# A change to a kernel

A Trainium2 kernel in raw Bass. Each change is traced through the code before it is run; then its result is given, and at the end why.

## The inputs

From the reference program:

~~~python
D_MODEL = 1024
BATCH = 1
SEQ = 1024
DEPTH = 1
D_MIX = D_MODEL
D_POOL = D_MIX // 2
D_LRU = D_MIX - D_POOL
POOL_WINDOWS = (2, 4, 8, 16)
N_POOL_GROUPS = len(POOL_WINDOWS)
POOL_GROUP_WIDTH = D_POOL // N_POOL_GROUPS
LRU_HEADS = 8
LRU_BLOCK = D_LRU // LRU_HEADS
CONV_WIDTH = 4
LRU_C = 8.0
D_FF = 4 * D_MODEL
PLE_DIM = 256
RMS_EPS = 1e-6
D_IN_PROJ = D_POOL + D_LRU + D_LRU
MIX_WIDTH = D_MODEL
ATTN_WIDTH = MIX_WIDTH // 2
SSM_WIDTH = MIX_WIDTH - ATTN_WIDTH
HEAD_DIM = 64
N_HEADS = ATTN_WIDTH // HEAD_DIM
DILATED_BRANCHES = ((128, 1), (512, 4), (2048, 16))
BLOCK = 128
SSM_GROUP = 16
N_SSM_GROUPS = SSM_WIDTH // SSM_GROUP
STATE_DIM = 64
D_FF_2 = 2816
IN_WIDTH = 3 * ATTN_WIDTH + SSM_WIDTH
NORM_EPS = 1e-6
DT_MIN = 1e-3
DT_MAX = 1e-1
_drawn_inputs = setup_inputs
def setup_inputs(seed=0):
    out = dict(first_inputs(seed))
    for name, value in second_inputs(seed + 1).items():
        if name != "x":
            out[name + "_2"] = value
    return out
def setup_inputs(seed=0):
    import zlib
    import numpy as np
    out = dict(_drawn_inputs(seed))
    spreads = {}
    factors = {'pool_b': 5.984,
     'conv_b': 5.14,
     'gate_a_b': 62.697,
     'gate_x_b': 43.799,
     'norm_ple_g': 8.0,
     'b_ple_gate': 64.0,
     'a_re_2': 200.0,
     'b_glu_2': 25.201,
     'ffn2_post_g_2': 3.535,
     'a_im_2': 35.368,
     'log_dt_2': 42.384,
     'b_re_2': 48.152,
     'b_im_2': 49.736,
     'c_re_2': 48.632,
     'c_im_2': 49.256}
    for name, (base, spread) in spreads.items():
        noise = np.random.default_rng([zlib.crc32(name.encode()), seed]).standard_normal(out[name].shape)
        drawn = base * np.exp(spread * noise) if base else spread * noise
        out[name] = __import__('jax').numpy.asarray(drawn.astype(out[name].dtype))
    for name, factor in factors.items():
        out[name] = (out[name] * factor).astype(out[name].dtype)
    return out
~~~

## The kernel

This version passes the check below. Parts that the changes do not touch are left out, as marked.

~~~python
import concourse.bass as bass
from concourse import mybir
from contextlib import ExitStack
import math
P = 128
S = 1024
D = 1024
NT = S // P
KD = D // P
HALF = 512
UNIT = 1024
EPS = 1e-6
# ... lines 13 to 17 left out
N_HEADS = 8
# ... lines 19 to 34 left out
def program(nc, x, p, stream, cols, rows, gate_mats, pool_mats, inv_count, ssm_g, ssm_bc, x_mid, out):
# ... lines 36 to 41 left out
    with ctx:
        def at(name, offset, shape, dt=f32):
            return nc.alloc_sbuf_tensor_at(name, [P] + shape, dt, offset=SBUF_BASE + offset)
        def sem(name):
            return ctx.enter_context(nc.semaphore(name))
        KB = 1024
        OFF_A, OFF_B, OFF_ACC, OFF_XN = 0, 64 * KB, 128 * KB, 160 * KB
# ... lines 49 to 60 left out
        ps = ctx.enter_context(nc.psum_tensor("ps", [P, 8, HALF], f32))
# ... lines 62 to 76 left out
        dve_chain = sem("dve_chain")
        act_chain = sem("act_chain")
        chained = {"dve": 0, "act": 0}
        def link_dve(dve, ins):
            chained["dve"] += 1
            ins.then_inc(dve_chain, 1)
            dve.wait_ge(dve_chain, chained["dve"])
# ... lines 84 to 101 left out
        def take(user, counts):
            kind = type(user).__name__.lower()
            user.base.update({s: taken.get((kind, s), 0) for s in counts})
            for s, total in counts.items():
                if (kind, s) not in shared:
                    shared[kind, s] = sem(f"{kind}_{s}")
                user.sem[s] = shared[kind, s]
                taken[kind, s] = taken.get((kind, s), 0) + total
        class Norm:
            def __init__(self, gain, Z, acc_ready, post=None, residual=False, final=False):
# ... lines 112 to 116 left out
                if not final:
                    take(self, dict(sq=NT, rms=NT, rinv=NT, xn=NT, tr=2 * KD, hi=2 * KD, lo=2 * KD))
# ... lines 119 to 121 left out
        def post_act(act, N, t):
            act.wait_ge(*N.acc_ready(t))
            nc.scalar.activation(junk[:, :], acc[:, t, :], ACT.Square,
                                 accum_out=ss_post[:, t:t + 1]).then_inc(N.sem["psq"], 1)
            act.wait_ge(*N.at("psq", t + 1))
            nc.scalar.activation(rms_post[:, t:t + 1], ss_post[:, t:t + 1], ACT.Sqrt,
                                 bias=eps, scale=1.0 / D).then_inc(N.sem["prms"], 1)
# ... lines 129 to 137 left out
        def post_add_dve(dve, N, t):
# ... lines 139 to 141 left out
            nc.vector.scalar_tensor_tensor(out=a, in0=a, scalar=N.factor, in1=N.old(t), op0=ALU.mult,
                                           op1=ALU.add).then_inc(N.sem["res"], 1)
# ... lines 144 to 147 left out
        def pre_act(act, N, t):
# ... lines 149 to 152 left out
            nc.scalar.activation(junk[:, :], acc[:, t, :], ACT.Square,
                                 accum_out=ss_pre[:, t:t + 1]).then_inc(N.sem["sq"], 1)
            act.wait_ge(*N.at("sq", t + 1))
            nc.scalar.activation(rms_pre[:, t:t + 1], ss_pre[:, t:t + 1], ACT.Sqrt,
                                 bias=eps, scale=1.0 / D).then_inc(N.sem["rms"], 1)
# ... lines 158 to 163 left out
        def split_act(act, N, hf, ds=range(KD)):
            for d in ds:
                act.wait_ge(*N.at("tr", 8 * hf + d + 1))
                nc.scalar.activation(N.Z[:, d, 0, hf * HALF:(hf + 1) * HALF], ps[:, 6 + d % 2, :], ACT.Copy,
                                     scale=c_(N.gain, d)).then_inc(N.sem["hi"], 1)
# ... lines 169 to 199 left out
        def norm_pe_step(pe, N, hf, d):
# ... lines 201 to 207 left out
            last.then_inc(N.sem["tr"], 1)
# ... lines 209 to 228 left out
        sc = at("sc", OFF_B + 32 * KB, [8, S])
        UL, XB, R, I, T, AA, Q = (sc[:, i, :] for i in range(7))
        scx = at("scx", OFF_XN, [4, S])
        UP, W1, W2 = (scx[:, i, :] for i in range(3))
        G = [sc[:, 7, :], scx[:, 3, :]]
        Y = at("ystage", OFF_ACC, [8, S])
# ... lines 235 to 286 left out
        def out_of(m, half):
            kind = UNITS1[m][0]
            nth = sum(1 for k, _ in UNITS1[:m] if k == kind)
# ... lines 290 to 292 left out
        def lru_act(act, j):
            for kind in range(2):
                for half in range(2):
                    n = 4 * j + 2 * kind + half
                    act.wait_ge(gates_done, n + 1)
                    nc.scalar.activation((R, I)[kind][:, half * HALF:(half + 1) * HALF], ps[:, 4 + n % 2, :],
                                         ACT.Sigmoid, bias=c_(("gate_a_b", "gate_x_b")[kind], j)).then_inc(sig_done, 1)
# ... lines 300 to 302 left out
            nc.scalar.activation(AA, R, ACT.Exp, scale=c_neg[:, j:j + 1]).then_inc(ex_done, 1)
            nc.scalar.activation(T, R, ACT.Tanh, scale=c_pos[:, j:j + 1]).then_inc(th_done, 1)
            act.wait_ge(q_ready, j + 1)
            nc.scalar.activation(T, Q, ACT.Sqrt).then_inc(sq_done, 1)
        def act_mix1(act):
# ... lines 308 to 316 left out
            nc.scalar.activation(lr[1], lr[0], ACT.Exp, scale=-1.0).then_inc(cpos_ready, 1)
# ... lines 318 to 339 left out
        def dve_mix1(dve):
# ... lines 341 to 350 left out
            nc.vector.tensor_scalar(lr[2], L, -1.0, None, ALU.mult).then_inc(dve_chain, 1)
            chained["dve"] += 1
            dve.wait_ge(dve_chain, chained["dve"])
# ... lines 354 to 356 left out
            link_dve(dve, nc.vector.tensor_scalar(s_, e, 2.0, None, ALU.add))
# ... lines 358 to 360 left out
            link_dve(dve, nc.vector.tensor_scalar(sm, s2, 1.0 / 17, 1.0 / 15, ALU.mult, ALU.add))
            for n in (13, 11, 9, 7, 5, 3, 1):
                link_dve(dve, nc.vector.tensor_tensor(sm, sm, s2, ALU.mult))
                link_dve(dve, nc.vector.tensor_scalar(sm, sm, 1.0 / n, None, ALU.add))
            link_dve(dve, nc.vector.tensor_tensor(sm, sm, s_, ALU.mult))
            link_dve(dve, nc.vector.tensor_scalar(lr[2], lr[2], 0.0, LRU_C, ALU.max, ALU.mult))
            link_dve(dve, nc.vector.scalar_tensor_tensor(out=c_pos, in0=sm, scalar=2 * LRU_C, in1=lr[2],
                                                         op0=ALU.mult, op1=ALU.add))
            nc.vector.tensor_scalar(c_neg, c_pos, -1.0, None, ALU.mult).then_inc(cpos_ready, 1)
            def pool_out(i):
                for half in range(2):
                    dve.wait_ge(poolmm_done, 2 * i + half + 1)
                    nc.vector.tensor_scalar(Y[:, 3 - i, half * HALF:(half + 1) * HALF], ps[:, 4 + half, :],
                                            c_("pool_b", 3 - i), c_("pool_scale", 3 - i), ALU.add,
                                            ALU.mult).then_inc(pool_evac, 1)
            def convolve(j):
# ... lines 377 to 380 left out
                link_dve(dve, nc.vector.tensor_scalar(XB, UL, w(3), c_("conv_b", j), ALU.mult, ALU.add))
                for sh in range(1, 4):
                    ins = nc.vector.scalar_tensor_tensor(out=XB[:, sh:], in0=UL[:, :S - sh], scalar=w(3 - sh),
                                                         in1=XB[:, sh:], op0=ALU.mult, op1=ALU.add)
# ... lines 385 to 388 left out
            def window_means(i):
# ... lines 390 to 395 left out
                for step in range(j + 1):
                    dst = bufs[step % 2]
                    link_dve(dve, nc.vector.tensor_copy(dst[:, 0:width], src[:, 0:width]))
                    link_dve(dve, nc.vector.tensor_tensor(dst[:, width:], src[:, width:], src[:, :S - width], ALU.add))
# ... lines 400 to 405 left out
            def recur(j):
# ... lines 407 to 412 left out
                nc.vector.scalar_tensor_tensor(out=Q, in0=Q, scalar=1.0, in1=T, op0=ALU.add,
# ... lines 414 to 417 left out
                link_dve(dve, nc.vector.tensor_tensor_scan(R, AA, I, 0.0, ALU.mult, ALU.add))
# ... lines 419 to 447 left out
        def wide_pe(pe, W, ready, norm, order=tuple(range(KD)), banks=6):
            def part(half, t, i, first, last):
                k = order[i]
                slot = W.slots[4 * half + k // 2]
                return products(ps[:, (NT * half + t) % banks, :],
                                lambda h: W.acts[:, k, h, t * P:(t + 1) * P],
                                lambda h: slot[:, h, (k % 2) * HALF:(k % 2 + 1) * HALF], first, last)
            for i in range(KD):
                ready(i)
                pe.wait_ge(unit_ready, W.n0 + order[i] // 2 + 1)
                for t in range(banks):
                    ins = part(0, t, i, i == 0, i == KD - 1)
                    if i == KD - 1:
                        ins.then_inc(W.done, 1)
            for g in range(banks, 2 * NT):
                half, t = divmod(g, NT)
                if t == 0:
                    pe.wait_ge(unit_ready, W.n0 + 4 * half + 4)
                pe.wait_ge(W.evac_of, g - banks + 1)
# ... lines 467 to 472 left out
                last.then_inc(W.done, 1)
        def wide_hi(act, W, us):
            for u in us:
                make_hi(act, W.n0 + u, W.slots[u], W.before(u), (W.n0 + u) % 2)
        def wide_lo(dve, W, us):
            for u in us:
                make_lo(dve, W.n0 + u, W.slots[u], (W.n0 + u) % 2)
# ... lines 480 to 483 left out
        def dve_out1(dve, hooks):
            for g in range(2 * NT):
                half, t = divmod(g, NT)
                dve.wait_ge(w_out.done, g + 1)
                dve.wait_ge(old_rows[g % 4], 16 * (g // 4 + 1))
                nc.vector.tensor_tensor(acc[:, t, half * HALF:(half + 1) * HALF], ps[:, g % 6, :], rold[:, g % 4, :],
                                        ALU.add).then_inc(res1, 1)
                hooks.get(g - NT, lambda: None)()
        class Feed:
            def __init__(self, n, gated, Z, W, first_unit, before, add_first):
                self.n, self.gated, self.Z, self.W, self.n0 = n, gated, Z, W, first_unit
# ... lines 495 to 524 left out
            def down_slot(self, c, f):
                last = isinstance(c, int) and c == self.n - 1
                return self.W[:, f if last else 2 + f]
        def h_slot(F, par, f):
            return F.W[:, 4 + 2 * par + f]
# ... lines 530 to 535 left out
        def feed_up_pe(pe, F, c, par, norm=None):
            for g in range(2 * F.nU):
# ... lines 538 to 558 left out
                tall_group(pe, F.Z, F.W[:, j % 2], KD, half, up_bank(c, j, half), each).then_inc(F.sem["up"], 1)
# ... lines 560 to 624 left out
        def conversions(F, c, j):
# ... lines 626 to 628 left out
            if j == F.nU - 2 and not first:
                for f in range(2):
                    free = None if isinstance(c, int) and c == 1 else F.at("dn", NT * (c - 1))
                    todo.append((n, F.W[:, 2 + f], free))
                    n = n + 1
            if not (last and j >= F.nU - 2):
                todo.append((n, F.W[:, j % 2], F.at("up", 2 * F.nU * c + up_place(F, c, j, 1) + 1)))
            elif last and j == F.nU - 1:
                for f in range(2):
                    todo.append((F.last_n - 2 + f, F.W[:, f], F.at("up", 2 * F.nU * F.n)))
# ... lines 639 to 654 left out
        def feed_dve_down(dve, F, c, hooks={}, tiles=range(NT), after=None, since=NT):
            n = NT * c if after is None else after
            for i, t in enumerate(tiles):
# ... lines 658 to 662 left out
                else:
                    if not (isinstance(c, int) and c == 0):
                        dve.wait_ge(*F.at("de", n + i - since + 1))
                    nc.vector.tensor_tensor(acc[:, t, :], acc[:, t, :], src, ALU.add).then_inc(F.sem["de"], 1)
# ... lines 667 to 706 left out
        def first_hi(act, F):
            for u in range(2):
                make_hi(act, F.n0 + u, F.W[:, u], F.before, (F.n0 + u) % 2)
        def first_lo(dve, F):
            for u in range(2):
                make_lo(dve, F.n0 + u, F.W[:, u], (F.n0 + u) % 2)
# ... lines 713 to 723 left out
        def ple_units():
            units = [(U_PLE + u, B[:, 4 + u], mlp.at("dn", mlp_all - 4)) for u in range(2)]
            for half in range(2):
                for u in range(4):
                    free = (mlp.at("dn", mlp_all - 4) if u < 2 else mlp.at("dn", mlp_all)) if half == 0 else (ple_done, NT)
                    units.append((U_PLE + 2 + 4 * half + u, B[:, PLE_SLOTS[u]], free))
# ... lines 730 to 740 left out
        def ple_pe(pe, norm_next):
            def p_transposes(q):
                kp, half = divmod(q, 2)
# ... lines 744 to 749 left out
            for g in range(2 * NT):
                half, t = divmod(g, NT)
# ... lines 752 to 788 left out
        def ple_act_p(act):
            for q in range(4):
                kp, half = divmod(q, 2)
# ... lines 792 to 796 left out
        def ple_dve_p(dve):
            for q in range(4):
                kp, half = divmod(q, 2)
# ... lines 800 to 807 left out
        def ple_dve(dve, hooks):
            def bias(g):
                half, t = divmod(g, NT)
# ... lines 811 to 813 left out
                nc.vector.tensor_tensor(vtmp[:, g % 2, :], ps[:, 2 * (g % 3), :],
                                        gb[:, 0, half * HALF:(half + 1) * HALF], ALU.add).then_inc(ple_v, 1)
# ... lines 816 to 818 left out
            bias(0)
            for g in range(2 * NT):
                half, t = divmod(g, NT)
                if g + 1 < 2 * NT and g not in late:
                    bias(g + 1)
# ... lines 824 to 829 left out
                nc.vector.tensor_tensor(acc[:, t, half * HALF:(half + 1) * HALF],
                                        acc[:, t, half * HALF:(half + 1) * HALF], vtmp[:, 2 + g % 2, :],
                                        ALU.add).then_inc(ple_res, 1)
# ... lines 833 to 835 left out
                if g in late:
                    bias(g + 1)
# ... lines 838 to 854 left out
        QK = at("qk", OFF_ACC, [8, S])
# ... lines 856 to 915 left out
        def proj_act(act):
            for n, (m, half) in enumerate(QK_ORDER):
# ... lines 918 to 921 left out
                nc.scalar.activation(QK[:, m, half * HALF:(half + 1) * HALF], ps[:, n % 4, :],
                                     ACT.Copy, scale=HEAD_DIM ** -0.5 if m < 4 else 1.0).then_inc(qk_out, 1)
# ... lines 924 to 954 left out
        G32 = slice(0, N_GROUPS)
# ... lines 956 to 972 left out
        wr, wi, th, kk_, r_, _, s2_, cm1, e1, inv, x0, x1 = gt[:12]
        def ssm_params_act(act):
            act.wait_ge(g_in, 16)
            nc.scalar.activation(dt_, ldt, ACT.Exp).then_inc(g_a, 1)
            act.wait_ge(g_d, 1)
            nc.scalar.activation(th, wr, ACT.Tanh, scale=0.5).then_inc(g_a, 1)
            nc.scalar.activation(QG[:, 4, :], wr, ACT.Exp, scale=float(GT)).then_inc(g_a, 1)
            act.wait_ge(g_d, 2)
            nc.scalar.activation(QG[:, 3, :], r_, ACT.Sin).then_inc(g_a, 1)
            nc.scalar.activation(s2_, r_, ACT.Sin, scale=0.5).then_inc(g_a, 1)
        def ssm_params_dve(dve):
# ... lines 984 to 988 left out
            link(ts(kk_, wi, 1.0 / TWO_PI, ROUND, ALU.mult, ALU.add))
            link(ts(kk_, kk_, -ROUND, None, ALU.add))
            link(stt(out=r_, in0=kk_, scalar=-C1, in1=wi, op0=ALU.mult, op1=ALU.add))
            link(stt(out=r_, in0=kk_, scalar=-C2, in1=r_, op0=ALU.mult, op1=ALU.add))
            link(stt(out=r_, in0=kk_, scalar=-C3, in1=r_, op0=ALU.mult, op1=ALU.add))
            ts(r_, r_, 3.1415925, -3.1415925, ALU.min, ALU.max).then_inc(g_d, 1)
            dve.wait_ge(g_a, 3)
            link(ts(x0, th, -1.0, 1.0, ALU.mult, ALU.add))
# ... lines 997 to 1000 left out
            link(ts(QG[:, 2, :], cm1, 1.0, None, ALU.add))
            link(ts(x0, e1, 1.0, None, ALU.add))
# ... lines 1003 to 1005 left out
            link(tt(x1, x1, cm1, ALU.add))
            link(tt(x0, are, are, ALU.mult))
            link(tt(inv, aim, aim, ALU.mult))
            link(tt(inv, inv, x0, ALU.add))
# ... lines 1010 to 1012 left out
            link(tt(e1, e1, x0, ALU.add))
# ... lines 1014 to 1018 left out
        def ssm_powers_dve(dve):
# ... lines 1020 to 1032 left out
            for _ in range(2):
# ... lines 1034 to 1046 left out
        NB, GB = N_HEADS, N_GROUPS // N_HEADS
        bufs_ssm = []
        for o in (OFF_B + 40 * KB + 256, OFF_B):
            bufs_ssm.append(dict(
# ... lines 1051 to 1082 left out
        def cmul(eng, link, dst, dsts, src, srcs, pr, spi, tmp, last=None):
# ... lines 1084 to 1091 left out
            eng.tensor_tensor(dst, t[0], t[1], ALU.add)
# ... lines 1093 to 1097 left out
        def ssm_prepare_dve(dve, b):
            bf = bufs_ssm[b % 2]
            gs = slice(GB * b, GB * b + GB)
# ... lines 1101 to 1137 left out
        def ssm_skip_dve(dve, b):
            gs = slice(GB * b, GB * b + GB)
# ... lines 1140 to 1143 left out
            nc.vector.tensor_tensor(kkb[0:GROUP, :, 0:GROUP], kkb[0:GROUP, :, 0:GROUP], kd[0:GROUP],
                                    ALU.add).then_inc(kk_d, 1)
        def ssm_scan_dve(dve, b, part):
# ... lines 1147 to 1160 left out
            link(nc.vector.tensor_tensor(m1b[:, :], m1b[:, :], m2b[:, :], ALU.add))
            for i in range(GB):
                g = GB * b + i
                ins = nc.vector.tensor_tensor_scan(yb[:, i, :], RHO[:, g:g + 1].to_broadcast([P, P]),
                                                   m1b[:, i * P:(i + 1) * P], 0.0, ALU.mult, ALU.add)
# ... lines 1166 to 1172 left out
        def ssm_outputs_pool(pool, b):
            bf = bufs_ssm[b % 2]
            gs = slice(GB * b, GB * b + GB)
# ... lines 1176 to 1194 left out
        def ssm_step_pe(pe, n):
            b, s = divmod(n, NT)
# ... lines 1197 to 1240 left out
        def ssm_step_act(act, n):
            b, s = divmod(n, NT)
# ... lines 1243 to 1259 left out
        def ssm_step_dve(dve, n, prepare):
            b, s = divmod(n, NT)
# ... lines 1262 to 1267 left out
            for _ in range(S5_PIECES[s]):
                next(prepare, None)
        S5_PIECES = (1, 0, 0, 1, 2, 2, 1, 2)
        yf = at("yf", OFF_XN, [4, S])
        YH = A[:, 4:8]
        glu_w = at("glu_w", OFF_ACC, [2, 2, UNIT], f32r)
        sg = at("sg", OFF_ACC + 16 * KB, [2, HALF])
        pr_ = at("pr", OFF_ACC + 20 * KB, [2, HALF])
        yt_tr, yt_f, yt_hi, yt_lo = (sem(s) for s in ("yt_tr", "yt_f", "yt_hi", "yt_lo"))
        gl_done, gl_s, gl_p, gl_hi, gl_lo = (sem(s) for s in ("gl_done", "gl_s", "gl_p", "gl_hi", "gl_lo"))
        def glu_unit(u):
            return U_GLU + u, glu_w[:, u], (at_s, NA)
        def eighths(X, half):
            return X.rearrange("p (c t) -> p t c", t=GT)[:, 4 * half:4 * half + 4, :]
        def glu_pe(pe):
            pe.wait_ge(s5_g, 8)
            for q in range(8):
                j, half = divmod(q, 2)
                if q >= 2:
                    pe.wait_ge(yt_f, q - 1)
                for t in range(4):
                    tt_ = 4 * half + t
                    last = nc.tensor.transpose(ps[:, 2 + q % 2, t * P:(t + 1) * P],
                                               U[:, tt_, j * P:(j + 1) * P], ident[:, :])
                last.then_inc(yt_tr, 1)
            pe.wait_ge(ot_lo, 8)
            pe.wait_ge(yt_lo, 8)
            pe.wait_ge(unit_ready, U_GLU + 2)
            for g in range(8):
                j, half = divmod(g, 2)
                if g >= 4:
                    pe.wait_ge(gl_s, g - 3)
                slot = glu_w[:, j // 2]
                for k in range(4):
                    c0 = (j % 2) * HALF + k * P
                    last = products(ps[:, (0, 1, 4, 5)[g % 4], :], lambda h: slot[:, h, c0:c0 + P],
                                    lambda h: YH[:, k, h, half * HALF:(half + 1) * HALF], k == 0, k == 3)
                last.then_inc(gl_done, 1)
        def glu_act(act):
            for q in range(8):
                j, half = divmod(q, 2)
                act.wait_ge(yt_tr, q + 1)
                nc.scalar.activation(eighths(yf[:, j, :], half), ps[:, 2 + q % 2, :].rearrange("p (t c) -> p t c", t=4),
                                     ACT.Copy).then_inc(yt_f, 1)
                if half:
                    act.wait_ge(yt_f, q + 1)
                    nc.scalar.activation(YH[:, j, 0, :], yf[:, j, :], ACT.Copy).then_inc(yt_hi, 1)
            for g in range(8):
                j, half = divmod(g, 2)
                act.wait_ge(gl_done, g + 1)
                if g >= 2:
                    act.wait_ge(gl_p, g - 1)
                nc.scalar.activation(sg[:, g % 2, :], ps[:, (0, 1, 4, 5)[g % 4], :], ACT.Sigmoid,
                                     bias=c_("b_glu", j)).then_inc(gl_s, 1)
                act.wait_ge(gl_p, g + 1)
                nc.scalar.activation(B[:, 4 + j, 0, half * HALF:(half + 1) * HALF], pr_[:, g % 2, :],
                                     ACT.Copy).then_inc(gl_hi, 1)
        def glu_dve(dve):
            for j in range(4):
                dve.wait_ge(yt_hi, j + 1)
                nc.vector.tensor_tensor(YH[:, j, 1, :], yf[:, j, :], YH[:, j, 0, :].bitcast(f32),
                                        ALU.subtract).then_inc(yt_lo, 2)
            for g in range(8):
                j, half = divmod(g, 2)
                cut = slice(half * HALF, (half + 1) * HALF)
                dve.wait_ge(gl_s, g + 1)
                if g >= 2:
                    dve.wait_ge(gl_lo, g - 1)
                nc.vector.tensor_tensor(pr_[:, g % 2, :], yf[:, j, cut], sg[:, g % 2, :], ALU.mult).then_inc(gl_p, 1)
                dve.wait_ge(gl_hi, g + 1)
                nc.vector.tensor_tensor(B[:, 4 + j, 1, cut], pr_[:, g % 2, :], B[:, 4 + j, 0, cut].bitcast(f32),
                                        ALU.subtract).then_inc(gl_lo, 1)
        dist = at("dist", OFF_A, [S])
        lmul = at("lmul", OFF_A + 4 * KB, [S])
        ib = at("ib", OFF_A + 48 * KB, [S], i32)
        ibf = at("ibf", OFF_A + 48 * KB, [S])
        xb_i = at("xb_i", OFF_A + 52 * KB, [S], i32)
        xb_f = at("xb_f", OFF_A + 52 * KB, [S])
        bias_h = at("bias_h", OFF_A + 8 * KB, [2, S])
        sco = at("sco", OFF_A + 16 * KB, [2, S])
        prob = at("prob", OFF_A + 24 * KB, [2, S])
# ... lines 1349 to 1360 stand in the diff
            d, L, xi, x_, y_ = dist[:, cut], lmul[:, cut], xb_i[:, cut], xb_f[:, cut], ibf[:, cut]
            link(nc.vector.tensor_copy(d, ib[:, cut]))
            link(ts(xi, ib[:, cut], 3, None, ALU.bitwise_and))
            link(ts(L, xi, 0.0, None, ALU.is_equal))
            link(stt(out=L, in0=d, scalar=512.0, in1=L, op0=ALU.is_le, op1=ALU.mult))
            link(stt(out=L, in0=d, scalar=128.0, in1=L, op0=ALU.is_le, op1=ALU.add))
            link(ts(xi, ib[:, cut], 15, None, ALU.bitwise_and))
            link(stt(out=L, in0=xi, scalar=0.0, in1=L, op0=ALU.is_equal, op1=ALU.add))
            link(stt(out=L, in0=d, scalar=0.0, in1=L, op0=ALU.is_ge, op1=ALU.mult))
            link(ts(x_, L, 2.0, math.log(2.0), ALU.is_ge, ALU.mult))
            link(ts(y_, L, 3.0, math.log(1.5), ALU.is_ge, ALU.mult))
            link(tt(x_, x_, y_, ALU.add))
# ... lines 1373 to 1391 stand in the diff
                for k in range(i + 1):
                    last = nc.tensor.transpose(ps[:, 4 + k // 4, (k % 4) * P:(k % 4 + 1) * P],
# ... lines 1394 to 1400 stand in the diff
                for k in range(i + 1):
                    last = nc.tensor.matmul(ps[:, 6, 0:HEAD_DIM], probT[:, n % 2, k, :],
                                            V[:, k, h * HEAD_DIM:(h + 1) * HEAD_DIM], start=k == 0, stop=k == i)
# ... lines 1404 to 1414 stand in the diff
                    values(n - 1)
            values(NA - 1)
            pe.wait_ge(at_o, NA)
            for q in range(8):
                j, half = divmod(q, 2)
                if q >= 2:
                    pe.wait_ge(ot_lo, q - 1)
                for t in range(4):
                    last = nc.tensor.transpose(ps[:, q % 2, t * P:(t + 1) * P],
                                               O[:, 4 * half + t, j * P:(j + 1) * P], ident[:, :])
# ... lines 1425 to 1431 stand in the diff
                w = (i + 1) * P
                nc.scalar.activation(probT[:, n % 2, 0:i + 1, :].rearrange("p a b -> p (a b)"),
                                     ps[:, 4:6, :].rearrange("p a b -> p (a b)")[:, 0:w], ACT.Copy).then_inc(at_pt, 1)
# ... lines 1435 to 1445 stand in the diff
                    ssm_step_act(act, n - 1)
            rest(NA - 1)
            ssm_step_act(act, NA - 1)
            for u in range(2):
                hi_of(act, glu_unit(u))
            for q in range(8):
                j, half = divmod(q, 2)
                act.wait_ge(ot_tr, q + 1)
                nc.scalar.activation(B[:, j, 0, half * HALF:(half + 1) * HALF], ps[:, q % 2, :],
                                     ACT.Copy).then_inc(ot_hi, 1)
        def att_dve(dve):
            link = lambda ins: link_dve(dve, ins)
            def head_bias(h, cut=slice(0, S)):
                nc.vector.scalar_tensor_tensor(out=bias_h[:, h % 2, cut], in0=dist[:, cut], scalar=-2.0 ** (-(h + 1.0)),
                                               in1=lmul[:, cut], op0=ALU.mult, op1=ALU.add).then_inc(dve_chain, 1)
# ... lines 1461 to 1467 stand in the diff
                dve.wait_ge(at_s, n + 1)
                if n >= 2:
                    dve.wait_ge(at_e, n - 1)
# ... lines 1471 to 1482 stand in the diff
                dve.wait_ge(at_pv, n + 1)
                nc.vector.tensor_scalar(O[:, i, h * HEAD_DIM:(h + 1) * HEAD_DIM], ps[:, 6, 0:HEAD_DIM],
                                        rd_[:, n:n + 1], None, ALU.mult).then_inc(at_o, 1)
# ... lines 1486 to 1513 stand in the diff
            for u in range(2):
                lo_of(dve, glu_unit(u))
            for q in range(8):
                j, half = divmod(q, 2)
                dst = B[:, j, :, half * HALF:(half + 1) * HALF]
                dve.wait_ge(ot_hi, q + 1)
                nc.vector.tensor_tensor(dst[:, 1, :], ps[:, q % 2, :], dst[:, 0, :].bitcast(f32),
                                        ALU.subtract).then_inc(ot_lo, 1)
        mix_out = sem("mix_out")
        mixo = Wide("mixo", B, [A[:, u] for u in range(8)], U_MIXO,
                    lambda u: (at_pv, NA) if u < 4 else (gl_done, 8), mix_out)
        n_ffn2 = Norm("g_ffn2", B, lambda t: (mix_out, NT + t + 1), post=1, residual=True)
        n_ffn2.gb_count, n_ffn2.old_count, n_ffn2.factor, n_ffn2.kept = 2, 2, 1.0, x_mid[2]
        ffn2 = Feed(D_FF2 // P // CHUNK, True, B, A, U_FFN2, (mixo.done, NT), False)
        ffn2.acc_stored = mid_stored[2]
        n_last = Norm(None, None, ffn2.acc_done, post=0, residual=True, final=True)
        n_last.gb_count, n_last.old_count, n_last.factor, n_last.kept = 3, 3, 0.5, out
        old_s, old_r = at("old_s", OFF_A + 16 * KB, [4, D]), at("old_r", OFF_ROLD, [2, D])
        n_ffn2.old = lambda t: old_r[:, t - 4, :] if t in (4, 5) else old_s[:, t % 6, :]
        old_b = at("old_b", OFF_B, [NT, D])
        n_last.old = lambda t: old_b[:, t, :]
        N_UNITS = ffn2.last_n
        def dve_mixo(dve, hooks):
            for g in range(2 * NT):
                half, t = divmod(g, NT)
                dve.wait_ge(mixo.done, g + 1)
                nc.vector.tensor_copy(acc[:, t, half * HALF:(half + 1) * HALF], ps[:, g % 6, :]).then_inc(mix_out, 1)
                hooks.get(g - NT, lambda: None)()
        def ple_norm_hooks(dve):
            N = n_ple
            return ({},
                    {t: (lambda t=t: pre_dve(dve, N, t - 1)) for t in (1, 2, 3)},
                    {4: lambda: pre_dve(dve, N, 3), 5: lambda: split_dve(dve, N, 0, (0, 1, 2)),
                     6: lambda: split_dve(dve, N, 0, (3, 4)), 7: lambda: split_dve(dve, N, 0, (5, 6))},
                    {4: lambda: [split_dve(dve, N, 0, (7,)), ple_lo(dve, 0, 1)],
                     5: lambda: [pre_dve(dve, N, 4), ple_lo(dve, 1, 2)],
                     6: lambda: [pre_dve(dve, N, 5), ple_lo(dve, 2, 3)],
                     7: lambda: ple_lo(dve, 3, 4)})
        def mix2_act(act):
            N = n_mix2
            sqrt_ready(act)
            post_act(act, N, 0)
            post_act(act, N, 1)
            pre_act(act, N, 0)
            post_act(act, N, 2)
            post_act(act, N, 3)
            pre_act(act, N, 1)
            pre_act(act, N, 2)
            pre_act(act, N, 3)
            hi_of(act, qk_unit(0))
            split_act(act, N, 0, (0, 1, 2))
            post_act(act, N, 4)
            split_act(act, N, 0, (3, 4))
            post_act(act, N, 5)
            split_act(act, N, 0, (5, 6, 7))
            hi_of(act, qk_unit(1))
            post_act(act, N, 6)
            post_act(act, N, 7)
            pre_act(act, N, 4)
            hi_of(act, qk_unit(2))
            pre_act(act, N, 5)
            pre_act(act, N, 6)
            hi_of(act, qk_unit(3))
            pre_act(act, N, 7)
            split_act(act, N, 1)
        def mix2_norm_hooks(dve):
            N = n_mix2
            return ({},
                    {1: lambda: post_dve(dve, N, 0), 2: lambda: post_scale_dve(dve, N, 1),
                     3: lambda: post_add_dve(dve, N, 1)},
                    {4: lambda: [post_dve(dve, N, 2), pre_dve(dve, N, 0)],
                     5: lambda: [post_scale_dve(dve, N, 3), pre_dve(dve, N, 1)],
                     6: lambda: [post_add_dve(dve, N, 3), pre_dve(dve, N, 2)],
                     7: lambda: pre_dve(dve, N, 3)},
                    {4: lambda: split_dve(dve, N, 0, (0, 1, 2)), 5: lambda: split_dve(dve, N, 0, (3, 4)),
                     6: lambda: [split_dve(dve, N, 0, (5, 6)), lo_of(dve, qk_unit(0)), split_dve(dve, N, 0, (7,))],
                     7: lambda: lo_of(dve, qk_unit(1))})
        def mix2_norm_rest(dve):
            N = n_mix2
            post_dve(dve, N, 4)
# ... lines 1594 to 1652 left out
        def _(sp):
# ... lines 1654 to 1678 left out
        def _(pool):
# ... lines 1680 to 1691 left out
            for g in range(2 * NT):
                half, t = divmod(g, NT)
# ... lines 1694 to 1716 left out
            nc.gpsimd.iota(ib[:, S - 256:], [[-1, 256]], base=256 - P, channel_multiplier=1).then_inc(io_done, 1)
            nc.gpsimd.iota(ib[:, :S - 256], [[-1, S - 256]], base=S - P, channel_multiplier=1).then_inc(io_done, 1)
# ... lines 1719 to 1736 left out
        def _(act):
# ... lines 1738 to 1782 left out
        def _(dve):
# ... lines 1784 to 1812 left out
        def _(pe):
# ... lines 1814 to 1828 left out
def pack(i):
# ... lines 1830 to 1840 left out
    def feed(up, dn, nU):
# ... lines 1842 to 1844 left out
        for c in range(n):
            for j in range(nU):
                if j == nU - 2 and c:
                    out += [dn[CHUNK * (c - 1)], dn[CHUNK * (c - 1) + 1]]
                if nxt < len(up):
                    out.append(up[nxt])
# ... lines 1851 to 1902 left out
def kernel(**inputs):
# ... lines 1904 to 1910 left out
    x_mid = nc.dram_tensor("x_mid", (3, S, D), f32, kind="Internal").ap()
    out = nc.dram_tensor("out", (S, D), f32, kind="ExternalOutput").ap()
    program(nc, x_mid=x_mid, out=out, **aps)
    r = run_bass_kernel_spmd(nc, [packed], core_ids=[0])
    return np.asarray(r.results[0]["out"]).reshape(1, S, D)
~~~

## The check

Each version is built for the chip and then run in the instruction-level simulator with its race detector on. The run must end, and the outputs must be finite and agree with the reference within bounds. A version can fail by a data race, a semaphore race, a deadlock, NaN or inf, wrong values, a read of memory that it has not written, or a refusal by the build. The simulator fills memory that was never written with NaN and refuses most reads of bytes that still belong to an earlier tile.

## Change 1, to the kernel above

~~~diff
--- before.py
+++ after.py
@@ -1349,12 +1349,15 @@
         probT = at("probT", OFF_A + 32 * KB, [2, NT, P])
         O = at("att_o", OFF_A + 40 * KB, [NT, HALF])
         stats = at("stats", OFF_B + 31 * KB, [4, N_HEADS * NT])
-        mx_, nm_, den_, rd_ = (stats[:, i, :] for i in range(4))
+        _, nm_, den_, rd_ = (stats[:, i, :] for i in range(4))
         io_done = sem("io_done")
-        at_s, at_m, at_n, at_e, at_tr, at_pt, at_pv, at_r, at_o = (sem(f"at_{s}") for s in (
-            "s", "m", "n", "e", "tr", "pt", "pv", "r", "o"))
+        at_s, at_m, at_e, at_tr, at_pt, at_pv, at_r, at_o = (sem(f"at_{s}") for s in (
+            "s", "m", "e", "tr", "pt", "pv", "r", "o"))
         ot_tr, ot_hi, ot_lo = sem("ot_tr"), sem("ot_hi"), sem("ot_lo")
         NA = N_HEADS * NT
+        def block_of(n):
+            pair, r = divmod(n, 2 * NT)
+            return 2 * pair + r % 2, r // 2
         def bias_dve(dve, cut):
             ts, tt, stt = nc.vector.tensor_scalar, nc.vector.tensor_tensor, nc.vector.scalar_tensor_tensor
             link = lambda ins: link_dve(dve, ins)
@@ -1373,19 +1376,21 @@
             link(ts(y_, L, 1.0, -1e30, ALU.is_lt, ALU.mult))
             link(tt(L, x_, y_, ALU.add))
         def att_pe(pe):
-            def scores(n):
-                h, i = divmod(n, NT)
-                rows_ = slice(64 * (h % 2), 64 * (h % 2) + 64)
+            def scores_pair(m):
+                h, i = block_of(2 * m)
                 W = (i + 1) * P
-                if n >= 2:
-                    pe.wait_ge(at_m, n - 1)
+                if m:
+                    pe.wait_ge(at_m, 2 * m)
                 for c0 in range(0, W, HALF):
                     w = min(HALF, W - c0)
-                    last = nc.tensor.matmul(ps[:, 2 * (n % 2) + c0 // HALF, 0:w], QK[rows_, h // 2, i * P:(i + 1) * P],
-                                            QK[rows_, 4 + h // 2, c0:c0 + w], start=True, stop=True)
-                last.then_inc(at_s, 1)
+                    for r in range(2):
+                        rows_ = slice(64 * r, 64 * r + 64)
+                        last = nc.tensor.matmul(ps[:, 2 * r + c0 // HALF, 0:w], QK[rows_, h // 2, i * P:(i + 1) * P],
+                                                QK[rows_, 4 + h // 2, c0:c0 + w], start=True, stop=True)
+                        if c0 + w == W:
+                            last.then_inc(at_s, 1)
             def transposes(n):
-                i = n % NT
+                i = block_of(n)[1]
                 pe.wait_ge(at_e, n + 1)
                 if n:
                     pe.wait_ge(at_pt, n)
@@ -1394,7 +1399,7 @@
                                                prob[:, n % 2, k * P:(k + 1) * P], ident[:, :])
                 last.then_inc(at_tr, 1)
             def values(n):
-                h, i = divmod(n, NT)
+                h, i = block_of(n)
                 pe.wait_ge(at_pt, n + 1)
                 if n:
                     pe.wait_ge(at_o, n)
@@ -1404,11 +1409,10 @@
                 last.then_inc(at_pv, 1)
             pe.wait_ge(qk_out, 16)
             pe.wait_ge(u_out, GT)
-            scores(0)
-            scores(1)
+            scores_pair(0)
             for n in range(NA):
-                if n + 2 < NA:
-                    scores(n + 2)
+                if n % 2 == 0 and n + 2 < NA:
+                    scores_pair(n // 2 + 1)
                 transposes(n)
                 ssm_step_pe(pe, n)
                 if n:
@@ -1425,7 +1429,7 @@
                 last.then_inc(ot_tr, 1)
         def att_act(act):
             def rest(n):
-                i = n % NT
+                i = block_of(n)[1]
                 act.wait_ge(at_tr, n + 1)
                 if n >= 2:
                     act.wait_ge(at_pv, n - 1)
@@ -1435,11 +1439,11 @@
             act.wait_ge(u_out, GT)
             ssm_inputs_act(act, 0)
             for n in range(NA):
-                w = (n % NT + 1) * P
-                act.wait_ge(at_n, n + 1)
+                w = (block_of(n)[1] + 1) * P
+                act.wait_ge(at_m, n + 1)
                 if n >= 2:
                     act.wait_ge(at_tr, n - 1)
-                nc.scalar.activation(prob[:, n % 2, 0:w], sco[:, n % 2, 0:w], ACT.Exp, bias=nm_[:, n:n + 1],
+                nc.scalar.activation(prob[:, n % 2, 0:w], sco[:, n % 2, 0:w], ACT.Exp, bias=nm_[:, n:n + 1], scale=-1.0,
                                      accum_out=den_[:, n:n + 1]).then_inc(at_e, 1)
                 if n:
                     rest(n - 1)
@@ -1461,7 +1465,7 @@
                 chained["dve"] += 1
                 return chained["dve"]
             def maximum(n, made):
-                h, i = divmod(n, NT)
+                h, i = block_of(n)
                 w = (i + 1) * P
                 if i == 0:
                     dve.wait_ge(dve_chain, made)
@@ -1471,12 +1475,10 @@
                 b = 2 * (n % 2)
                 nc.vector.tensor_tensor_reduce(out=sco[:, n % 2, 0:w],
                                                in0=ps[:, b:b + 2, :].rearrange("p a b -> p (a b)")[:, 0:w],
-                                               in1=bias_h[:, h % 2, S - w:S], scale=1.0, scalar=-3e38, op0=ALU.add,
-                                               op1=ALU.max, accum_out=mx_[:, n:n + 1]).then_inc(at_m, 1)
-                dve.wait_ge(at_m, n + 1)
-                nc.vector.tensor_scalar(nm_[:, n:n + 1], mx_[:, n:n + 1], -1.0, None, ALU.mult).then_inc(at_n, 1)
+                                               in1=bias_h[:, h % 2, S - w:S], scale=-1.0, scalar=3e38, op0=ALU.add,
+                                               op1=ALU.min, accum_out=nm_[:, n:n + 1]).then_inc(at_m, 1)
             def finish(n):
-                h, i = divmod(n, NT)
+                h, i = block_of(n)
                 dve.wait_ge(at_e, n + 1)
                 nc.vector.reciprocal(rd_[:, n:n + 1], den_[:, n:n + 1]).then_inc(at_r, 1)
                 dve.wait_ge(at_r, n + 1)
@@ -1486,28 +1488,27 @@
             near, middle, far = slice(S - 256, S), slice(HALF, S - 256), slice(0, HALF)
             dve.wait_ge(io_done, 1)
             bias_dve(dve, near)
-            made = [head_bias(0, near)]
+            made = [head_bias(h, near) for h in range(2)]
             maximum(0, made[0])
             for n in range(NA):
                 if n % NT == 0:
                     prepare = ssm_prepare_dve(dve, n // NT + 1) if n // NT + 1 < NB else iter(())
-                if n == 1 or n == 3:
-                    dve.wait_ge(dve_chain, made[0])
+                if n == 3 or n == 7:
+                    dve.wait_ge(dve_chain, made[1])
                 if n >= 2:
                     finish(n - 2)
                 if n + 1 < NA:
-                    maximum(n + 1, made[(n + 1) // NT])
-                if n == 0:
+                    maximum(n + 1, made[block_of(n + 1)[0]])
+                if n == 1:
                     dve.wait_ge(io_done, 2)
                     bias_dve(dve, middle)
-                    made[0] = head_bias(0, middle)
-                if n == 2:
+                    made = [head_bias(h, middle) for h in range(2)]
+                if n == 4:
                     bias_dve(dve, far)
-                    made[0] = head_bias(0, far)
-                if n == 4:
-                    made.append(head_bias(1))
-                if n % NT == NT - 1 and n // NT + 2 < N_HEADS:
-                    made.append(head_bias(n // NT + 2))
+                    made = [head_bias(h, far) for h in range(2)]
+                if n % (2 * NT) >= 2 * NT - 3 and len(made) < N_HEADS and n % (2 * NT) < 2 * NT - 1:
+                    dve.wait_ge(at_m, n + 2)
+                    made.append(head_bias(len(made)))
                 ssm_step_dve(dve, n, prepare)
             finish(NA - 2)
             finish(NA - 1)
~~~

### Trace

1. The hunks, in the diff's order.
   - Stats: the name `mx_` is dropped, row 0 of `stats` is unused, semaphore `at_n` is dropped, and `block_of(n)` is new.
   - `att_pe`: `scores(n)` becomes `scores_pair(m)`. It touches PSUM banks 0 to 3, `QK`, `at_s` and the wait on `at_m`. `transposes` and `values` take their indices from `block_of`.
   - `att_act`: widths come from `block_of`, the wait is on `at_m` instead of `at_n`, and Exp gains `scale=-1.0`.
   - `maximum`: scale is -1, the reduction is `min` from 3e38, and it accumulates straight into `nm_`. The wait and the negation are gone.
   - `att_dve` loop: `bias_h` is made for two heads at once, at other trips, and with a new `at_m` wait.

2. Index map. `block_of(0)`=(0,0), (1)=(1,0), (2)=(0,1), (14)=(0,7), (15)=(1,7), (16)=(2,0), (63)=(7,7). So h%2 equals n%2, and each (h,i) appears once. `values` reads `V` at h, `O` is written at (i,h), and `stats` columns stay keyed by n. Maximum, exp, transposes, copy, values and finish all use the same map. No index is left on the old one in the printed lines.

3. Score banks. For m=0, W=128: r=0 writes bank 0 and r=1 writes bank 2, each with an `at_s` increment, giving 1 then 2. For i=4, W=640: c0=0 writes banks 0 and 2 without an increment because 512 is not W. Then c0=512, w=128 writes banks 1 and 3, each with an increment. `maximum(2m)` waits `at_s` for 2m+1, which is the last r=0 matmul. `b = 2 * (n % 2)` gives banks 0-1 for even n and 2-3 for odd n, matching `2 * r`.
   Could bank 1 be seen before bank 0 has landed? The Trainium skill's TensorE page says matmuls complete in program order, so the later increment covers the earlier chunk.

4. Row tiles. The r=0 matmul uses partitions 0-63 and r=1 uses 64-127, so they may overlap in the array. The skill's PSUM page forbids different row tiles in one bank at the same time. Their banks are {0,1} and {2,3}, disjoint. While DVE reads banks 0-1 of an even block, PE may still finish bank 3, which is another bank. No collision.

5. Bank reuse. `if m: pe.wait_ge(at_m, 2 * m)` demands maxima of blocks 0 to 2m-1. Pair 1 at PE trip n=0 waits `at_m` 2, so both readers of banks 0-3 have finished. At the last trip, n=60, pair 31 waits 62. This closes write-after-read for all four banks.

6. Is there now a cycle, since the wait is one block stronger for even n? PE trip n (even) waits for `maximum(n+1)`, issued in DVE trip n before `ssm_step_dve(n)`.
   - That maximum needs `at_s` n+2, already given by pair n/2, and `at_e` n, the exp of block n-1 in ACT trip n-1.
   - Before it comes `finish(n-2)`, needing `at_pv` n-1. `values(n-2)` is issued in PE trip n-1.
   - ACT trip n-1 needs `at_m` n (DVE trip n-2) and `at_tr` n-2. `rest(n-2)` needs `at_tr` n-1, from PE trip n-2.
   All come from earlier trips. For odd n, `maximum(n+1)` needs pair (n+1)/2, issued in PE trip n-1 after `at_m` n+1, which DVE trip n-1 gives. The waits inside `ssm_step_*` are left out. A DVE step that waits on PE or ACT work of its own index remains satisfiable as far as the waits on `at_m` go, since those of PE trip n and ACT trip n+1 need only `maximum(n+1)`, issued before `ssm_step_dve(n)`. No printed cycle.

7. First bias pieces. `made` holds two near pieces, chain values k and k+1. `maximum(0, made[0])` waits k with k+1 still outstanding. Could another increment meet it? Both increments come from one engine whose queue is strict FIFO, so k is the slot 0 write. `maximum(1, made[1])` waits k+1.
   Blocks 2 and 3 have w=256, starting at column 768: near only. Block 4 (i=2, w=384) starts at 640 and needs middle. Middle is issued at n=1, and `if n == 3 or n == 7` waits `made[1]` before `maximum(4)`. Blocks 4 to 7 reach column 512 at most. Block 8 (w=640) starts at 384 and needs far, made at n=4; n=7 waits before `maximum(8)`. All reads are covered, and the later chain value covers slot 0 as well.

8. Are the pieces written while an unfinished maximum still reads the slot? At n=1 the newest is `maximum(2)`, reading from 768 while middle ends at 768. At n=4 it is `maximum(5)`, reading from 640 while far ends at 512. Disjoint.

9. Later heads. At n=13, `maximum(14)` has been issued, the last reader of slot 0 for head 0. `dve.wait_ge(at_m, n + 2)` waits 15, so it has finished before `head_bias(2)` overwrites slot 0. At n=14 the wait is 16 and block 15 is done before `head_bias(3)`. At n=15, `maximum(16, made[2])` has i=0 and waits. n=16 does the same for head 3. Heads 4, 5 come at 29, 30 and heads 6, 7 at 45, 46. At 61 `len(made)` is 8 and nothing is written. This closes the overwrite.

10. The removed DVE wait after the reduction. What else leaned on it? `sco[n%2]` reuse waits `at_e` n-1, which follows ACT's read, itself after `at_m`. `nm_` is read by ACT only, after `act.wait_ge(at_m, n + 1)`. `mx_` has no printed reader left. Row 0 of `stats` unwritten is harmless in the printed lines.

11. Arithmetic. If out is (in0+in1)·scale, `sco` = -(s+b), the min is -(max) and goes to `nm_`, and Exp computes exp(s+b-max). The mask of -1e30 becomes +1e30, and 3e38 exceeds it, so the initial value never wins. Exp of about -1e30 gives 0. Would a scale applied to in0 alone break this? It would give b-s and wrong values. The printed 1.0 did not separate the cases and the Trainium skill does not state where this operand acts. The keyword `scale`, separate from the initial `scalar`, fits a scale on the combined result, but no printed line proves it. `min` is an ordinary ALU op, already used in `ssm_params_dve`, though not as a reducing op there.

12. Early use of `bias_h` slot 1. It lies at OFF_A+12 KiB and is now written before `maximum(0)`, after `io_done` 1. `dist`, `lmul` and slot 0 in the same region are written at that same time. The earlier readers of A are in left-out lines, so that release is not shown.

13. The end. `glu_w` overlays `QK` and is released by `(at_s, NA)`. The 64th increment is the r=1 matmul of pair 31, the last `QK` read. `glu_pe` writes banks 2-3 after `pe.wait_ge(at_o, NA)`, which follows every maximum. Closed.

14. Weighing. No ordering fault appears. The riskiest new access is the overwrite of `bias_h` at n=13 and 14, closed by `dve.wait_ge(at_m, n + 2)`. The residual doubt is the place of `scale` in the reduction, which would show as wrong values. The forecast is a pass.

Verdict before the run: it passes the check (chance of passing: 83 in 100).

### Result

The version passed the check. It also gave the right result on a Trainium2 chip.

## Why change 1 passed

A near version failed with a data race:

~~~text
RaceCondition: Single-core race (core 0)
WRITE(bias_h_116) without proper synchronization with prior op READ(bias_h_116) which is DVE instruction #1367, but this WRITE is only synchronized with DVE instructions through #1365.
[cut]
~~~

From that version to this one:

~~~diff
--- before.py
+++ after.py
@@ -1508,4 +1508,5 @@
                     made = [head_bias(h, far) for h in range(2)]
                 if n % (2 * NT) >= 2 * NT - 3 and len(made) < N_HEADS and n % (2 * NT) < 2 * NT - 1:
+                    dve.wait_ge(at_m, n + 2)
                     made.append(head_bias(len(made)))
                 ssm_step_dve(dve, n, prepare)
~~~

The easiest break is the reuse of `bias_h`. The change drops the old `dve.wait_ge(at_m, n + 1)` after each reduction, and it makes the next two heads' biases at n=13 and n=14 of each sixteen. At n=13 `maximum(14, ...)` has just been issued and reads slot 0 of `bias_h`; `head_bias(2)` then rewrites slot 0. `dve.wait_ge(at_m, n + 2)` waits for 15, which is blocks 0 to 14 finished. At n=14 it waits for 16, which covers `maximum(15)` before `head_bias(3)` rewrites slot 1.

Without that line the simulator reports a write of `bias_h` against DVE read #1367, synchronized only through #1365. The message does not name the pair. Likely #1367 is `maximum(14)`: `finish` issues a reciprocal that is waited on by `at_r`, then the `O` product, then the reduction, which fits 1365, 1366, 1367.

The rule comes from the message: issue order on DVE does not count as completion there, so the overwrite needs a wait or an explicit drain that shows the reader complete. The Trainium skill measures same-engine read-after-write hazards; for this write-after-read it gives no measurement. Earlier the removed wait gave this order.

The trace in hindsight. The forecast was right. Step 9 decided it: it matched `dve.wait_ge(at_m, n + 2)` to the last reader of each slot, at waits 15 and 16, and the near version's race confirms that line's need. Step 11 rested on a guess about where `scale` acts; the passing values settle that it agrees with the reference. Steps 6 and 12 rested on left-out lines (the `ssm_step_*` waits, earlier readers of the region of `bias_h`); the pass shows no deadlock and no reported race there in the simulator, and the chip run gave the right result.

To carry over. When a change removes a wait that followed a reading instruction, check every buffer that instruction read, and find the wait or explicit drain that shows it complete before the same engine overwrites each one.
